# A change to a kernel

A Trainium2 kernel in raw Bass. Each change is traced through the code before it is run; then its result is given, and at the end why.

## The inputs

From the reference program:

~~~python
D_MODEL = 1024
BATCH = 1
SEQ = 512
DEPTH = 1
MEM_LEN = 256
RMS_EPS = 1e-6
RW_HEADS = 8
RW_HEAD_DIM = 64
RW_WIDTH = RW_HEADS * RW_HEAD_DIM
DECAY_LORA = 64
AAA_LORA = 64
LNX_EPS = 64e-5
L2_EPS = 1e-12
SW_HEADS = 8
SW_KV_HEADS = 2
SW_GROUP = SW_HEADS // SW_KV_HEADS
SW_HEAD_DIM = 64
SW_WIDTH = SW_HEADS * SW_HEAD_DIM
SW_KV_WIDTH = SW_KV_HEADS * SW_HEAD_DIM
WINDOW = 128
BLOCK = 128
ROPE_THETA = 10000.0
NEG_INF = -1e30
X_HEADS = 4
X_HEAD_DIM = 128
X_WIDTH = X_HEADS * X_HEAD_DIM
N_BRANCHES = 3
IN_SPLITS = (RW_WIDTH, RW_WIDTH, RW_WIDTH, DECAY_LORA, AAA_LORA, RW_WIDTH,
             SW_WIDTH, SW_KV_WIDTH, SW_KV_WIDTH, SW_WIDTH,
             X_WIDTH, X_WIDTH,
             N_BRANCHES * D_MODEL)
IN_WIDTH = sum(IN_SPLITS)
N_MEM = 256
A_HEADS = 8
HEAD_DIM = 64
A_WIDTH = A_HEADS * HEAD_DIM
IDX_HEADS = 4
IDX_DIM = 64
TOPK_MAX = 256
Q_BLOCK = 128
B_GROUPS = 8
B_WIDTH = D_MODEL - A_WIDTH
CONV_B_WIDTH = 31
MIX_WIDTH = A_WIDTH + B_WIDTH
D_FF = 2816
def setup_inputs(seed=0):
    out = dict(first_inputs(seed))
    for name, value in second_inputs(seed + 1).items():
        if name != "x":
            out[name + "_2"] = value
    return out
def setup_inputs(seed=0):
    import zlib
    import numpy as np
    out = dict(_drawn_inputs(seed))
    spreads = {}
    factors = {'mem_norm_g': 8.0,
     'w2': 3.443,
     'a0': 2.819,
     'k_k': 3.345,
     'lnx_g': 2.698,
     'lnx_b': 8.0,
     'q_norm_g': 8.0,
     'k_norm_g': 8.0,
     'sinks': 8.0,
     'xq_norm_g': 8.0,
     'xk_norm_g': 8.0,
     'norm_mix_g_2': 3.431,
     'conv_b_b_2': 3.574,
     'ln_b_g_2': 5.698,
     'ln_b_b_2': 7.142,
     'norm_cross_g_2': 8.0,
     'norm_mem_g_2': 8.0,
     'norm_ffn_g_2': 3.988,
     'ffn_conv_b_2': 6.032,
     'norm_final_g_2': 2.952}
    for name, (base, spread) in spreads.items():
        noise = np.random.default_rng([zlib.crc32(name.encode()), seed]).standard_normal(out[name].shape)
        drawn = base * np.exp(spread * noise) if base else spread * noise
        out[name] = __import__('jax').numpy.asarray(drawn.astype(out[name].dtype))
    for name, factor in factors.items():
        out[name] = (out[name] * factor).astype(out[name].dtype)
    return out
~~~

## The kernel

This version passes the check below. Parts that the changes do not touch are left out, as marked.

~~~python
import math
from contextlib import ExitStack
import numpy as np
import concourse.bass as bass
from concourse import mybir
P = 128
T = 512
NT = T // P
D = 1024
KD = D // P
M = 256
HD = 64
# ... lines 13 to 17 left out
SEL = NT - 1
RING = 4
PB = 8
MASKED = -1e30
TAKEN = -3.3e38
EXP_HALF = math.exp(-0.5)
LN_SHIFT = 30
# ... lines 25 to 42 left out
def constants():
# ... lines 44 to 48 left out
    row, col = i[:, None], i[None, :]
# ... lines 50 to 73 left out
    after = np.where(col > row, MASKED, 0.0)
# ... lines 75 to 80 left out
        self.sem, self.n = sem, 0
# ... lines 82 to 84 left out
def build(nc, xt, memt, mem2t, weights, cols_d, cst_d, wa2_d, pos_d, pos2_d, out_d):
# ... lines 86 to 90 left out
    ADD, SUB, MUL, MAX, MIN = ALU.add, ALU.subtract, ALU.mult, ALU.max, ALU.min
    with ExitStack() as ctx:
# ... lines 93 to 102 left out
        trig = sb("trig", [P, 2, T])
# ... lines 104 to 119 left out
        ya, yb, yc = take(4, T), take(4, T), take(4, T)
# ... lines 121 to 137 left out
        E = [xq[:, 0], xq[:, 1], xq[:, 2], xq[:, 3], km2[:, 0], km2[:, 1]]
# ... lines 139 to 179 left out
        pos2_raw = take(T)
        ang = take(2, T)
# ... lines 182 to 211 left out
        def col(name, i=0, n=1, of=cols):
            o, m = COLS[name]
            assert i + n <= m
            return of[:, o + i:o + i + n]
        def con(name, i=0, n=P):
            o, m = CST[name]
            return cst[:, o + i * n:o + (i + 1) * n]
# ... lines 219 to 222 left out
        cst_in, cols_in, wa2_in, pos_in, pos2_in, mem_in, mem2_in, out_done = (signal(n) for n in (
            "cst_in", "cols_in", "wa2_in", "pos_in", "pos2_in", "mem_in", "mem2_in", "out_done"))
# ... lines 225 to 230 left out
        halves, trig_ready = signal("halves"), signal("trig_ready")
# ... lines 232 to 234 left out
        lora_ready, decay_ready, exps_ready, head_done, rk_ready = (signal(n) for n in (
            "lora_ready", "decay_ready", "exps_ready", "head_done", "rk_ready"))
        th_ready, silu_done = signal("th_ready"), signal("silu_done")
# ... lines 238 to 244 left out
        merged_ready = signal("merged_ready")
# ... lines 246 to 260 left out
        sin_ready, decay_th, u_zero = (signal(n) for n in ("sin_ready", "decay_th", "u_zero"))
# ... lines 262 to 275 left out
        stage("attention fill", *[A8] * (4 + 4 + 8 + 4))
        QUARTERS = (("dve", 0), ("dve", 0), ("dve", 0), ("dve", 2 * KD))
        stage("gates", *[*QUARTERS, V4, V4] * len(GATES))
        GATE_SETS = len(GATES)
        GATE_PAIRS = 7 + 2 + 2
# ... lines 281 to 284 left out
        stage("w_out", *[("dve", 2 * KD)] * FAST)
# ... lines 286 to 302 left out
        def stage_groups(name, after):
            return groups[start[name]:start[after]]
        FILL1 = stage_groups("attention fill", "gates")
        CROSSKV = [(who, n or KD) for who, n in stage_groups("cross kv", "conv norm")]
        GATED = [("dve", 4), ("dve", 4), ("dve", 4), ("act", 2), ("dve", 4), ("dve", 4)] * GATE_SETS
        nblocks = sum(n for _, n in groups)
        assert nblocks == weights.shape[0] * PB, (nblocks, weights.shape)
        NPANEL = nblocks // PB
# ... lines 311 to 318 stand in the diff
        for q in range(GATE0, GATE0 + 24 * len(GATES), 48):
            for a, n in ((0, 8), (8, 4), (12, 8), (20, 4)):
# ... lines 321 to 336 left out
        for j in range(4):
            edges = [0, 2, 4, 6, 8, 10, 11] if j % 2 == 0 else [0, 1, 3, 5, 7, 9, 11]
            for a, b in zip(edges, edges[1:]):
                CHUNKS.append((j, a, b, len(source)))
# ... lines 341 to 343 left out
        for first in (GLU - 64, OUT2 + 32, OUT2 + 32 + 64):
            at = source.index(first)
            assert source[at:at + 64] == [*range(first, first + 64)]
            source[at:at + 64] = [first + KD * tile + b for tile in PAIRED for b in range(KD)]
        assert sorted(source) == [*range(nblocks)]
        panel_parts, panel_count = [], []
        for p in range(NPANEL):
            ids = source[p * PB:(p + 1) * PB]
            parts = [0] + [b for b in range(1, PB) if ids[b] != ids[b - 1] + 1 or ids[b] % PB == 0] + [PB]
            panel_parts.append([(a, b, ids[a] // PB, ids[a] % PB) for a, b in zip(parts, parts[1:])])
            panel_count.append(len(panel_parts[p]) + (panel_count[p - RING] if p >= RING else 0))
        last_user = []
        nb = 0
        for g, (_, n) in enumerate(groups):
            nb += n
            while len(last_user) < nb // PB:
                last_user.append((dense_done, g + 1))
# ... lines 361 to 373 left out
        FASTS = ("w_out", "cross q", "cross o")
        FIRST_SET = {"front sets": 0, "gates": 6, "gates a": 14, "w_out": 18, "cross q": 22, "cross o": 26}
# ... lines 376 to 393 left out
        def window_jobs():
            jobs = []
            for b in range(NT):
                k0 = max(b - 1, 0) * P
                nk = (b + 1) * P - k0
                for kv in range(2):
                    for u_ in range(2):
                        rows, pairs = slice(64 * u_, 64 * u_ + 64), slice(2 * kv, 2 * kv + 2)
                        score = [[(memq[rows, 2 * kv + i, tok(b)], skd[rows, kv, k0:k0 + nk])] for i in range(2)]
                        pv = [(lambda o, rows=rows: o[rows, 0:2 * P],
                               [(sv[:, k0 // P + s, kv * HD:kv * HD + HD], lambda pt, s=s: pt[:, 2 * s * P:2 * (s + 1) * P])
                                for s in range(nk // P)])]
                        mask = con("causal", 1) if b == 0 else con("band", 0, 2 * P)
                        head = COLS["sinks"][0] + 4 * kv + u_
                        jobs.append((nk, HD ** -0.5, score, mask, cols[:, head:head + 3:2], pv,
                                     lambda o, rows=rows: o[rows, 0:2 * P].rearrange("p (i t) -> p i t", i=2),
                                     yb[rows, pairs, tok(b)], yb[rows, pairs, tok(b)]))
            return jobs
        def memory_jobs():
            jobs = []
            for hd in range(4):
                for j in range(2):
                    score = [[(xq[:, hd, tok(2 * j + u_)], km[:, hd, :])] for u_ in range(2)]
                    pv = [(lambda o: o[:, 0:2 * P],
                           [(vm[:, s, tok(hd)], lambda pt, s=s: pt[:, 2 * s * P:2 * (s + 1) * P]) for s in range(2)])]
                    dst = yc[:, hd, tok(j, 2 * P)]
                    jobs.append((M, P ** -0.5, score, None, None, pv, lambda o: o[:, 0:2 * P], dst, dst))
            return jobs
        def sparse_jobs():
            jobs = []
            for b in range(NT):
                nk = (b + 1) * P
                mask = con("causal", 1) if b == 0 else sel[:, b - 1, 0:nk]
                n = 2 if b < 2 else 1
                for p0 in range(0, 4, n):
                    for u_ in range(2):
# ... lines 430 to 433 left out
                        jobs.append((nk, HD ** -0.5, score, mask, None, pv,
# ... lines 435 to 437 left out
        def cross_jobs():
            jobs = []
            for hd in range(4):
                for j in range(2):
# ... lines 442 to 445 left out
                    jobs.append((M, (2 * P) ** -0.5, score, None, None, pv,
# ... lines 447 to 455 left out
                j for j in (i - 4, i - 3) if paired_with(i - 4, first) and j < n]
        def taken_in(i, n, first):
# ... lines 458 to 465 stand in the diff
        POOL_TAPS = TAPS - 1 + SPLIT - 1
        def even_fills(i):
# ... lines 468 to 474 left out
        def _(pe):
# ... lines 476 to 660 left out
            def stream(list_of_srcs):
                for srcs in list_of_srcs:
                    yield from dense_pairs(srcs)
            def fill(work, pairs=1):
                for _ in range(pairs):
                    next(work, None)
            def finish(work):
                for _ in work:
                    pass
# ... lines 670 to 672 left out
            def dense_tokens_pairs(src, tiles, n=P, normed=False):
                o = dense_bank()
                w = [weight() for _ in range(KD)]
                for t in range(tiles):
                    for c in range(KD):
                        if normed and t == 0:
                            next_h()
                        last = mm(o[:, t * n:(t + 1) * n], src[:, c, tok(t)], w[c][:, 0:n], start=c == 0, stop=c == KD - 1)
                        if t == tiles - 1 and c == KD - 1:
                            end_group(last)
                        if c % 4 == 3:
                            yield
# ... lines 685 to 705 left out
            def norm_sums(ones, norms, tiles, n=T, first=0):
                for i in range(norms):
                    o = take_bank("a")
                    for c in range(tiles):
                        state["sq"] += 1
                        pe.wait_ge(sq_ready.sem, state["sq"])
                        s = slot(first + i * tiles + c)
                        last = mm(o[:, 0:n], ones, s[:, 0:n], start=c == 0, stop=c == tiles - 1)
                    a_done.inc(last)
            def norm_total():
                state["total"] += 1
                pe.wait_ge(total_ready.sem, state["total"])
                single("a", con("ones"), slot(0))
# ... lines 719 to 722 left out
            def attention(jobs, work=iter(()), fills=even_fills, inject={}, first=99):
                n = len(jobs)
                v_of = []
                v_of_jobs.append(v_of)
                def scores(js):
                    lists, lasts = [], []
                    for j in js:
                        nk, _, score, *_ = jobs[j]
                        v_of.append(state["v"])
                        o = take_bank("v")
                        lists.append([(o[:, u_ * nk:(u_ + 1) * nk], a, b, c == 0, c == len(parts) - 1)
# ... lines 734 to 738 left out
                def weighed(js):
                    lists, lasts = [], []
                    for j in js:
# ... lines 742 to 745 left out
                        lists.append([(view(o), vs, ps(pt), s == 0, s == len(parts) - 1)
# ... lines 747 to 751 left out
                for i in range(n + 3):
                    ready = weighed_in(i, n, first)
                    scores(scored_in(i, n, first))
                    fill(work, fills(i)[0])
                    if len(ready) == 2:
                        weighed(ready)
                    if 2 <= i <= n + 1:
# ... lines 759 to 764 left out
                        for s in range(nk // P):
                            for u_ in range(U):
                                last = nc.tensor.transpose(o[:, (U * s + u_) * P:(U * s + u_ + 1) * P],
                                                           pbuf[:, u_ * nk + s * P:u_ * nk + (s + 1) * P], con("ident"))
                        a_done.inc(last)
                    fill(work, fills(i)[1])
                    if len(ready) == 1:
                        weighed(ready)
                    fill(work, fills(i)[2])
                    for f in inject.get(i, ()):
                        f()
            hs = [h[:, c, :] for c in range(KD)]
# ... lines 777 to 790 left out
            single("a", con("ones"), mem_squares[:, 0, :], M)
            memory_keys(1)
            for n in range(4):
                for _ in dense_tokens_pairs(memg, 2, normed=n == 0):
# ... lines 795 to 797 left out
            work = plain_sets("front sets", 6)
            fill(work, 7 + 2)
            norm_sums(con("ones"), 2, 1, M)
            fill(work)
            norm_sums(con("ones"), 2, 1, M, first=2)
            fill(work, 4 + 7 + 2)
            norm_sums(con("ones"), 2, 1)
# ... lines 805 to 818 stand in the diff
            dense(h)
            work = stream([hs] * 20)
            pe.wait_ge(norm_applied.sem, 2 + 4 + 4)
            def decay_sums(i):
                pe.wait_ge(lora_ready.sem, 1)
                single("a", wa2[0:64, tok(i)], lwa[0:64, :])
                single("a", wa2[64:128, tok(i)], lwa[64:128, :])
            def bonus_sum(i):
                pe.wait_ge(rk_ready.sem, i + 1)
# ... lines 828 to 844 stand in the diff
            ybs, ycs = ([y[:, c, :] for c in range(4)] for y in (yb, yc))
            work = gate_stream(ybs, ycs)
# ... lines 847 to 849 left out
            for t in range(NT):
                for hb in range(2):
                    it = 2 * t + hb
                    heads = [(4 * hb + j, (4 * hb + j) // 2, 64 * (j % 2)) for j in range(4)]
                    def gram(o, slot_, lhs, rhs):
                        done = []
                        for j, (hd, i, p0) in enumerate(heads):
                            at = (2 * slot_ + j // 2) * P
                            done.append(mm(o[:, j % 2, at:at + P], lhs[p0:p0 + 64, i, tok(t)], rhs[p0:p0 + 64, i, tok(t)],
                                           start=True, stop=True))
                        return done[2:]
                    def chunk_gram(o, slot_, lhs, rhs):
                        done = []
                        for j, (hd, i, p0) in enumerate(heads):
# ... lines 864 to 868 left out
                            done.append(last)
# ... lines 870 to 884 left out
                    if it == 0:
                        pe.wait_ge(o_read.sem, gates_from)
                    fill(work, 2)
                    if hb == 0:
                        for src in (bb, kk, k, v):
                            o = take_bank("a")
                            for i in range(4):
                                last = nc.tensor.transpose(o[:, tok(i)], src[:, i, tok(t)], con("ident"))
                            a_done.inc(last)
                    for l in range(1, 6):
# ... lines 895 to 900 left out
                        fill(work)
                        if l == 1:
                            pe.wait_ge(gram_ready.sem, 3 * it + 2)
                            pe.wait_ge(tm_ready.sem, 4 * (t + 1))
                            o = take_bank("a")
                            vh = vT[:, 4 * hb * HD:4 * (hb + 1) * HD].rearrange("p (h d) -> p h d", h=4)
                            a_done.inc(chunk_products(o, AK, vh))
                        pe.wait_ge(y_ready.sem, n_ml)
                        pe.wait_ge(xt_ready.sem, n_ml + it)
# ... lines 910 to 913 left out
                        v_done.inc(chunk_products(o, YT, XT))
                        if l == 1:
# ... lines 916 to 926 stand in the diff
                    for j, (hd, i, p0) in enumerate(heads):
                        last = mm(o[p0:p0 + 64, (j // 2) * P:(j // 2 + 1) * P], WU[:, j, 0:HD], RB[:, tok(j)], start=True, stop=True)
# ... lines 929 to 954 left out
                    fill(work, 2)
                pe.wait_ge(mn_ready.sem, 2 * (t + 1))
                if t == NT - 1:
                    finish(work)
                    last_fill = plain_sets("gates a", 4)
                    pe.wait_ge(o_read.sem, state["o"])
                for c in range(2):
# ... lines 962 to 964 left out
                    if cc == 7:
                        fill(last_fill)
# ... lines 967 to 981 left out
            fill(last_fill)
            for i in range(4):
                pe.wait_ge(lnx_ready.sem, 1)
                single("v", con("head_ones"), rwy[:, i, :])
                fill(last_fill)
            fill(last_fill)
            pe.wait_ge(v_read.sem, state["v"])
            fill(last_fill, 2)
            bufs["lo"] = gn_sq
            norm_sums(con("head_ones"), 2, 1)
            fill(last_fill)
            norm_sums(con("head_ones"), 2, 1, first=2)
            bufs["lo"] = sq
            finish(last_fill)
            for j in range(8):
                if j == 0:
                    pe.wait_ge(norm_applied.sem, 2 + 8 + 5 + 4 + 4)
                if j == 2:
                    state["total"] += 1
                    pe.wait_ge(total_ready.sem, state["total"])
                    single("a", con("ones"), mem2_squares[:, 0, :], M)
# ... lines 1003 to 1008 left out
            fast_stage("w_out", merged, lambda: pe.wait_ge(merged_ready.sem, 4), lambda: pe.wait_ge(merged_ready.sem, 8))
            NA = 2 + 8 + 5 + 4 + 4
            dense_scaled(PAIRED)
            dense_tokens(h, NT, 68)
            work = stream([hs] * 12)
            pe.wait_ge(dense_dve.sem, reads("dve", start["index"] + 1))
            for i in range(2):
                single("v", con("rot2"), qi[:, i, :])
            fill(work, 2)
            pe.wait_ge(dense_act.sem, reads("act", start["index"] + 2))
            single("v", con("rot2"), kraw)
            fill(work, 2)
            pe.wait_ge(rope_done.sem, 6 + 3)
            for t in range(SEL):
                nk = (2 + t) * P
                for hd in range(4):
                    p0 = 64 * (hd % 2)
                    single("a", qi[p0:p0 + 64, hd // 2, tok(1 + t)], kid[p0:p0 + 64, 0:nk], nk)
                    fill(work, hd % 2)
            fill(work, 22)
# ... lines 1029 to 1053 left out
            work = cross_kv()
# ... lines 1055 to 1084 left out
            attention(cross_jobs(), inject={1: [lambda: pe.wait_ge(qc_ready.sem, 8)]})
# ... lines 1086 to 1160 left out
        def _(act):
# ... lines 1162 to 1169 left out
            def do(ins, sig=act_chain):
                sig.inc(ins)
                act.wait_ge(sig.sem, sig.n)
# ... lines 1173 to 1181 left out
            def norm_squares(srcs, n=T, scales=None, after=None, first=0, applied=None):
                act.wait_ge(norm_applied.sem, st["norm"] if applied is None else applied)
                for i, s in enumerate(srcs, first):
                    if after is not None:
                        act.wait_ge(dense_dve.sem, after + i + 1)
                    do(fn(slot(i)[:, 0:n], s, ACT.Square, scale=1.0 if scales is None else scales[i]),
                       sq_ready if after is None else square_ready)
            def norm_rinv(cnt, ln_scale, eps, out_bias="zero", n=T, refined=False, first=0, between=None):
                for i in range(first, first + cnt):
                    o = a_in()
                    if refined:
                        do(fn(mean_square(i)[:, 0:n], o[:, 0:n], ACT.Identity, bias=eps, scale=ln_scale))
                    do(fn(slot(i)[:, 0:n], o[:, 0:n], ACT.Ln, bias=eps, scale=ln_scale), a_read)
                if between is not None:
                    between()
                for i in range(first, first + cnt):
                    do(fn(slot(i)[:, 0:n], slot(i)[:, 0:n], ACT.Exp, bias=col(out_bias), scale=-0.5), rinv_ready)
                st["norm"] += cnt
# ... lines 1200 to 1205 left out
            def silu_in(dst):
                o = dense_in()
                n = st["th"]
                if n >= 2:
                    act.wait_ge(silu_done.sem, n - 1)
                do(fn(dst, o[:, :], ACT.Copy, scale=0.5))
                do(fn(thz[:, n % 2], o[:, :], ACT.Tanh, scale=0.5), th_ready)
                dense_act_inc()
                st["th"] += 1
# ... lines 1215 to 1219 left out
            def raw_tile(n):
                o = dense_in()
                if n >= 2:
                    act.wait_ge(raw_used.sem, n)
                do(fn(raw[:, n % 2, 1:T + 1], o[:, :], ACT.Copy), raw_ready)
                dense_act_inc()
# ... lines 1226 to 1230 left out
            def read_through(reading, stage_, pairs):
                while reading["done"] < through(stage_, pairs):
                    if stage_[reading["done"]][0] == "act":
                        reading["todo"].pop(0)()
                    reading["done"] += 1
            def attention(jobs, stage_=(), todo=(), fills=even_fills, before={}, first=99):
                n = len(jobs)
                v_of = v_of_jobs.pop(0)
                reading = {"done": 0, "todo": list(todo)}
                for i in range(n + 2):
                    read_through(reading, stage_, issued(fills, i - 2))
                    if i in before:
                        before[i]()
                    if i < n:
                        nk, scale, score, mask, sinks, *_ = jobs[i]
                        st["p"] += 1
                        act.wait_ge(bias_ready.sem, st["p"])
                        s = (st["p"] - 1) % 4
                        sbuf = bufs["att"][0][:, s]
                        raw_scores = sbuf
                        if mask is None:
                            act.wait_ge(v_done.sem, v_of[i] + 1)
                            raw_scores = bank[2 + v_of[i] % 2]
                        for u_ in range(len(score)):
                            if sinks is not None:
                                do(fn(small[:, s, 6 + u_:7 + u_], sinks[:, u_:u_ + 1], ACT.Exp, bias=small[:, s, 2 + u_:3 + u_], scale=1.0))
                            do(fn(sbuf[:, u_ * nk:(u_ + 1) * nk], raw_scores[:, u_ * nk:(u_ + 1) * nk], ACT.Exp,
                                  bias=small[:, s, 2 + u_:3 + u_], scale=scale, accum_out=small[:, s, 4 + u_:5 + u_]),
                               exp_done if u_ == len(score) - 1 else act_chain)
                    if i >= 2:
                        nk, _, score, *_ = jobs[i - 2]
                        o = a_in()
                        st["pt"] += 1
                        if st["pt"] > 2:
                            act.wait_ge(o_done.sem, st["pt"] - 2 + (i >= 4 and paired_with(i - 4, first)))
                        w = len(score) * nk
                        do(fn(bufs["att"][1][:, (st["pt"] - 1) % 2, 0:w], o[:, 0:w], ACT.Copy), pt_ready)
                        a_read_inc()
                        read_through(reading, stage_, issued(fills, i - 1) + fills(i)[0])
                read_through(reading, stage_, 4 * len(stage_))
# ... lines 1271 to 1295 left out
            norm_rinv(1, 1.0 / D, col("eps6"))
# ... lines 1297 to 1299 left out
            norm_rinv(4, 1.0 / P, col("eps6"), n=M, refined=True)
            act.wait_ge(trig_ready.sem, 1)
            do(fn(trig[:, :, :], trig[:, :, :], ACT.Sin), sin_ready)
# ... lines 1303 to 1307 left out
            norm_rinv(4, 1.0 / P, col("eps6"), refined=True)
            def silu_of(n):
                if n >= 2:
                    act.wait_ge(silu_done.sem, n - 1)
# ... lines 1312 to 1319 left out
            norm_rinv(2, 1.0 / HD, col("eps6"), refined=True)
# ... lines 1321 to 1324 left out
            norm_rinv(2, 1.0 / HD, col("eps6"), refined=True, first=2)
            norm_rinv(1, 1.0 / HD, col("eps6"), refined=True, first=4)
            nc.scalar.preload_act_table_set("exp_and_others")
            copy_dense(sv, dense_in()[:, :].rearrange("p (s d) -> p s d", s=NT))
            act.wait_ge(raw_used.sem, 1)
            raw_tile(0)
            def kk_squares():
                act.wait_ge(raw_used.sem, 1 + 1)
# ... lines 1333 to 1341 stand in the diff
                o = a_in()
                do(fn(E[0], o[:, :], ACT.Tanh, bias=col("w0", i, of=half), scale=0.5), decay_th)
                a_read_inc()
                o = a_in()
                do(fn(E[5], o[:, :], ACT.Tanh, bias=col("a0", i, of=half), scale=0.5), decay_th)
                a_read_inc()
            def decay_exps(i):
                act.wait_ge(decay_ready.sem, i + 1)
                do(fn(E[1], E[2], ACT.Exp))
# ... lines 1351 to 1362 stand in the diff
            reading = {"done": 0, "todo": [gate] * GATE_SETS}
            act.wait_ge(o_read.sem, 24)
            for t in range(NT):
                for hb in range(2):
                    it = 2 * t + hb
                    read_through(reading, GATED, GATE_PAIRS * it)
                    if hb == 0:
# ... lines 1370 to 1376 left out
                    for l in range(1, 6):
# ... lines 1378 to 1380 left out
                        if l == 1:
                            o = a_in()
                            do(fn(aT[:, 4 * hb:4 * hb + 4, HD:P], o[:, 0:4 * HD].rearrange("p (h d) -> p h d", h=4), ACT.Copy), av_ready)
                            a_read_inc()
                        read_through(reading, GATED, GATE_PAIRS * it + 1 + l)
                    o = a_in()
                    if it:
                        act.wait_ge(mn_ready.sem, it)
                    do(fn(WU, o[:, :].rearrange("p (h d) -> p h d", h=4), ACT.Copy), wu_ready)
                    a_read_inc()
                    read_through(reading, GATED, GATE_PAIRS * it + 7)
            read_through(reading, GATED, GATE_PAIRS * GATE_SETS)
# ... lines 1393 to 1407 left out
                    do(fn(slot(i), x[:, tile, :], ACT.Square), square_ready)
            bufs.update(att=(SP2, PT2), sq=sq_hi2)
# ... lines 1410 to 1421 stand in the diff
                if i >= 2:
                    act.wait_ge(u_ready.sem, i - 1)
# ... lines 1424 to 1480 left out
            attention(sparse_jobs(), CROSSKV,
# ... lines 1482 to 1489 left out
            norm_squares([x[:, i, :] for i in range(KD)], after=reads("dve", start["w_out_2"] - 1))
# ... lines 1491 to 1494 left out
            attention(cross_jobs())
# ... lines 1496 to 1498 left out
            norm_rinv(1, 1.0 / D, col("eps6"))
# ... lines 1500 to 1528 left out
        def _(dve):
# ... lines 1530 to 1537 left out
            def do(ins, sig=dve_chain):
                sig.inc(ins)
                dve.wait_ge(sig.sem, sig.n)
# ... lines 1541 to 1543 left out
            def tt(out, a, b, op, sig=dve_chain):
                do(V.tensor_tensor(out, a, b, op), sig)
# ... lines 1546 to 1562 left out
            def read_through(reading, stage_, pairs):
                while reading["done"] < through(stage_, pairs):
                    f = reading["todo"].pop(0)
                    if f is not None:
                        f()
                    reading["done"] += 1
# ... lines 1569 to 1586 left out
            def angles(src, name, sig, which, raw_=tmp[:, 0], out=trig):
                dve.wait_ge(src.sem, 16)
                copy(tmp[:, 1], raw_.bitcast(i32))
                if which:
                    dve.wait_ge(rope_done.sem, 6)
                ts1(tmp[:, 1], tmp[:, 1], col(name), MUL)
                for c in range(2):
                    ts(tmp[:, 2], tmp[:, 1], 1 / (2 * math.pi), 0.25 * c, MUL, ADD)
                    ts(tmp[:, 2], tmp[:, 2], ROUND, ROUND, ADD, SUB)
                    a = tmp[:, 1]
                    for part in TWO_PI:
                        stt(tmp[:, 3], tmp[:, 2], -part, a, MUL, ADD)
                        a = tmp[:, 3]
                    if c:
                        ts1(tmp[:, 3], tmp[:, 3], col("half_pi"), ADD)
                    ts(out[:, c], tmp[:, 3], math.pi - 4e-7, -math.pi + 4e-7, MIN, MAX, sig if c else dve_chain)
# ... lines 1603 to 1648 left out
            def attention(jobs, stage_=(), todo=(), fills=even_fills, after={}, first=99):
                n = len(jobs)
                reading = {"done": 0, "todo": list(todo)}
# ... lines 1652 to 1730 left out
            def operand_sums(t1, t2, t3, t4, b11, b12, b21, b22, sig):
                tt(t1, b12, b11, SUB)
                tt(t2, b22, t1, SUB)
                tt(t4, b21, t2, SUB)
                tt(t3, b22, b12, SUB, sig)
            def weight_sums(out, a11, a12, a21, a22):
                tt(out[0], a21, a22, ADD, wsum_ready)
                tt(out[1], out[0], a11, SUB, wsum_ready)
                tt(out[2], a11, a21, SUB, wsum_ready)
                tt(out[3], a12, out[1], SUB, wsum_ready)
# ... lines 1741 to 1743 left out
            def fast_weights(name, n, parts=range(4)):
                g = start[name] + n * (6 if name == "gates" else 1)
                if n >= 2 and name != "gates":
                    dve.wait_ge(dense_done.sem, g - 1)
                a, b = (panel(group_panel(g) + i) for i in range(2))
                a11, a12, a21, a22 = a[:, 0:4], a[:, 4:8], b[:, 0:4], b[:, 4:8]
                out = [o.rearrange("p (a b) -> p a b", a=4) for o in set_sums(name, n)]
                for i in parts:
                    l, r_, op = ((a21, a22, ADD), (out[0], a11, SUB), (a11, a21, SUB), (a12, out[1], SUB))[i]
                    tt(out[i], l, r_, op, wsum_ready)
# ... lines 1754 to 1775 left out
            fast_weights("front sets", 0)
            early, late_ = ([h[:, c0:c0 + 4, t0:t0 + HT] for c0 in (0, 4)] for t0 in (0, HT))
            tt(t_h[0], late_[0], early[0], SUB, t_ready)
            tt(t_h[2], late_[1], late_[0], SUB, t_ready)
            tt(t_h[1], late_[1], t_h[0], SUB, t_ready)
            tt(t_h[3], early[1], t_h[1], SUB, t_ready)
            fast_weights("front sets", 1)
            plain_take("front sets", 0, xq[:, 0:2, :])
            angles(pos_in, "freq", trig_ready, 0)
            fast_weights("front sets", 2)
# ... lines 1786 to 1789 left out
            fast_weights("front sets", 3)
            for n in range(2):
                plain_take("front sets", 2 + n, yc[:, 2 * n:2 * n + 2, :])
                fast_weights("front sets", 4 + n)
# ... lines 1794 to 1802 left out
            dve.wait_ge(sin_ready.sem, 1)
            mixed = []
            def shifted(n):
                dve.wait_ge(raw_ready.sem, n + 1)
                cur, prev = raw[:, n % 2, 1:T + 1], raw[:, n % 2, 0:T]
                dst, m = MIXED[n]
# ... lines 1809 to 1821 stand in the diff
                dve.wait_ge(cst_in.sem, 16)
                do(V.tensor_tensor_scan(E[1], con("restart", 0, T), E[0], 0.0, MUL, ADD))
                sums = E[1].rearrange("p (c t) -> p c t", t=C)
# ... lines 1825 to 1832 stand in the diff
                stt(E[0], r[:, i, :], col("r_k", i), k[:, i, :], MUL, MUL, rk_ready)
                tt(bb[:, i, :], kk[:, i, :], E[5], MUL)
            def decay_apply(i):
                assert 8 + i in mixed
                dve.wait_ge(exps_ready.sem, i + 1)
                stt(kk[:, i, :], kk[:, i, :], -1.0, E[3], MUL, MUL)
                tt(bb[:, i, :], bb[:, i, :], E[4], MUL)
                tt(k[:, i, :], k[:, i, :], E[4], MUL)
                tt(r[:, i, :], r[:, i, :], E[1], MUL)
# ... lines 1842 to 1862 stand in the diff
                a, b = halves_of(dense_in())
                copy(c21, a)
                tt(c11, c21, b, ADD, dense_dve)
# ... lines 1866 to 1878 left out
            def gated(n, i):
                if i and n + 1 < GATE_SETS:
                    fast_weights("gates", n + 1)
# ... lines 1882 to 1887 left out
            reading = {"done": 0, "todo": [f for n in range(GATE_SETS) for f in (
                first_quarter, second_quarter, third_quarter, last_quarter,
                lambda n=n: gated(n, 0), lambda n=n: gated(n, 1))]}
            dve.wait_ge(silu_done.sem, 12)
            fast_weights("gates", 0)
# ... lines 1893 to 1907 left out
            incl = mask4(con("inclT"))
            def chunk4(name, i=0):
                return con(name, i, C).unsqueeze(1).unsqueeze(1).broadcast_to([P, 2, 2, C])
# ... lines 1911 to 1915 left out
            for t in range(NT):
                for hb in range(2):
                    it = 2 * t + hb
                    read_through(reading, GATED, GATE_PAIRS * it)
                    o = v_pair()
                    if it:
                        dve.wait_ge(ml_ready.sem, 5 * it)
                    tt(g4(AB), chunk_product(o, 0), chunk4("strictC"), MUL, gram_ready)
                    if it:
                        dve.wait_ge(wu_ready.sem, it)
# ... lines 1926 to 1934 left out
                    for l in range(1, 6):
# ... lines 1936 to 1947 left out
                        read_through(reading, GATED, GATE_PAIRS * it + 2 + l)
                    rs = r[:, 2 * hb:2 * hb + 2, tok(t)]
# ... lines 1950 to 1952 left out
                    copy(rwy[:, 2 * hb:2 * hb + 2, tok(t)], o[:, 0:2 * P].rearrange("p (i t) -> p i t", i=2), v_read)
                    o = v_in()
                    eye64 = con("ident64", 0, HD).unsqueeze(1).broadcast_to([P, 4, HD])
                    tt(tmp[:, 1, 0:4 * HD].rearrange("p (q d) -> p q d", q=4), o[:, 0:4 * HD].rearrange("p (q d) -> p q d", q=4), eye64, ADD, v_read)
                    mt = MT[:, :, 2 * hb * HD:2 * (hb + 1) * HD]
                    copy(mt, tmp[:, 1, 0:4 * HD].rearrange("p (c d) -> p c d", c=2))
# ... lines 1959 to 1965 stand in the diff
                    if cc:
                        o = v_in()
# ... lines 1968 to 1971 left out
                            tt(tmp[:, 2, 0:4 * HD], o[:, 0:4 * HD], NN[:, c], ADD, v_read)
                            src = tmp[:, 2, 0:4 * HD]
# ... lines 1974 to 1979 stand in the diff
            for i in range(4):
                o = v_in()
                stt(rwy[:, i, :], o[:, :], -1.0 / HD, rwy[:, i, :], MUL, ADD, v_read)
                signal_now(lnx_ready)
            fast_weights("gates a", 1)
            plain_take("gates a", 0, gates_a[:, 0:2, :])
            bufs["lo"] = gn_sq
            for i in range(4):
                if i == 2:
                    fast_weights("gates a", 2)
                ri = rinv_in(i)
                stt(tmp[:, 0], rwy[:, i, :], col("lnx_g", i), ri, MUL, MUL)
                stt(tmp[:, 0], tmp[:, 0], col("lnx_b", i), bonus[:, i, :], ADD, ADD)
                tt(ya[:, i, :], tmp[:, 0], ya[:, i, :], MUL, norm_applied)
# ... lines 1994 to 2000 stand in the diff
            plain_take("gates a", 3, gates_a[:, 6:8, :])
            def fast_operand(src, k, n=1):
# ... lines 2003 to 2007 left out
                if k < 4:
                    tt(t1, part(k, 1), part(k, 0), SUB, operand_ready if last else dve_chain)
                else:
                    tt(t2, part(k, 1), t1, SUB)
                    tt(t3, part(k, 1), part(k - 4, 1), SUB)
                    tt(t4, part(k, 0), t2, SUB, operand_ready if last else dve_chain)
# ... lines 2014 to 2031 left out
            def fast_add(name, scale, gain, between={}):
                for n in range(FAST):
# ... lines 2034 to 2040 left out
                    if n + 2 < FAST:
                        fast_weights(name, n + 2)
# ... lines 2043 to 2046 left out
            for j in range(8):
                dve.wait_ge(gates_th.sem, j // 2 + 1)
                o = dense_in()
# ... lines 2050 to 2057 stand in the diff
                if j < split:
                    o = bank[2 + j]
                stt(x[:, j, :], o[:, :], s, x[:, j, :], MUL, ADD, dense_dve)
# ... lines 2061 to 2074 left out
                        norm_applied if i == KD - 1 else dve_chain)
            for i in range(4):
                dve.wait_ge(x_in[i].sem, 2 * 16)
# ... lines 2078 to 2083 stand in the diff
                rope(qi[:, i, :], qi[:, i, :])
            dve.wait_ge(dense_act.sem, reads("act", start["index"] + 2))
            rope_keys()
            dve.wait_ge(dense_act.sem, reads("act", start["index"] + 3))
            for t in range(NT):
                ts1(vwi[:, t, HD:HD + 4], vwi[:, t, HD:HD + 4], 0.5, MUL)
            for t in range(SEL):
# ... lines 2091 to 2099 left out
                tt(sc[:, t, nk - P:nk], sc[:, t, nk - P:nk], con("causal", 1), ADD)
# ... lines 2101 to 2139 left out
            after = {t: (lambda t=t: selected(t)) for t in range(SEL)}
            after.update({i: (lambda i=i: conv_taps(4 if i < 16 else 3)) for i in range(SEL, 25)})
            attention(sparse_jobs(), CROSSKV, [None] * 16, sparse_fills, after, first=0)
            assert st["tap"] >= len(rest)
# ... lines 2144 to 2146 left out
            for j in range(KD):
# ... lines 2148 to 2150 left out
                if j == 5:
                    fast_weights("cross q", 0)
# ... lines 2153 to 2155 left out
            fast_weights("cross q", 1)
            ri = rinv_in(0)
            for n in range(FAST):
# ... lines 2159 to 2161 left out
                if n + 2 < FAST:
                    fast_weights("cross q", n + 2)
            signal_now(norm_applied)
            after = {i: (lambda i=i: fast_weights("cross o", i // 4, [i % 4])) for i in range(8)}
            after[5] = lambda: (fast_weights("cross o", 1, [1]), fast_operand(oc, 0, 2))
            after[7] = lambda: (fast_weights("cross o", 1, [3]), fast_operand(oc, 2, 2))
            after[9] = lambda: fast_operand(oc, 4, 2)
            after[11] = lambda: fast_operand(oc, 6, 2)
            attention(cross_jobs(), after=after)
# ... lines 2171 to 2300 left out
        def _(pool):
            G = nc.gpsimd
            def do(ins, sig=pool_chain):
                sig.inc(ins)
                pool.wait_ge(sig.sem, sig.n)
# ... lines 2306 to 2314 left out
            for t in range(NT):
                for hb in range(2):
                    pool.wait_ge(gram_ready.sem, 3 * (2 * t + hb) + 1)
# ... lines 2318 to 2325 left out
            pool.dma_start(pos2_raw.bitcast(i32), pos2_d).then_inc(pos2_in.sem, 16)
# ... lines 2327 to 2363 left out
def kernel(**inputs):
# ... lines 2365 to 2367 left out
    def tiles(m):
# ... lines 2369 to 2396 left out
    stream = np.concatenate([p.reshape(-1, P, P) for p in parts])
# ... lines 2398 to 2439 left out
~~~

## The check

Each version is built for the chip and then run in the instruction-level simulator with its race detector on. The run must end, and the outputs must be finite and agree with the reference within bounds. A version can fail by a data race, a semaphore race, a deadlock, NaN or inf, wrong values, a read of memory that it has not written, or a refusal by the build. The simulator fills memory that was never written with NaN and refuses most reads of bytes that still belong to an earlier tile. The race detector takes semaphore waits and drains, with what follows from them, as order. Queue order serves between TensorE's matmuls and transposes, except in the row-tile case below; on another engine it does not order a compute instruction's write after an earlier compute instruction's read, whatever the distance. It also counts as data races, when nothing orders them, two engines on one PSUM bank and 32-partition quadrant, reads included; two matmuls from different row tiles of one tiling mode into one bank and quadrant; and two Pool instructions in which different Q7 cores both read or both write the same 16 partitions, the cores being counted from each operand's start partition. A wait on an engine's compute instruction covers its earlier compute instructions. Most reads of SBUF or PSUM bytes last written under another tensor's name are refused, padding included.

## Change 1, to the kernel above

~~~diff
--- before.py
+++ after.py
@@ -311,8 +311,8 @@
         GLU, FRONT, OUT2_CONV, OUT2 = 696, 760, 952, 984
         QKV, XQ, YB, YC, YA, LWA, K_, R_, V_ = (KD * g for g in (8, 14, 18, 22, 26, 30, 31, 35, 39))
         source = [*range(QKV), *range(XQ, YB), *range(YC, YA), *range(QKV, XQ), *range(LWA, K_),
-                  *range(YB, YC), *range(K_, R_)]
-        for i in range(4):
+                  *range(K_, R_), *range(R_, R_ + KD), *range(YB, YC), *range(V_, V_ + KD)]
+        for i in range(1, 4):
             source += [*range(R_ + KD * i, R_ + KD * (i + 1)), *range(V_ + KD * i, V_ + KD * (i + 1))]
         source += range(YA, LWA)
         GATE0 = V_ + 4 * KD
@@ -458,8 +458,11 @@
             return [j for j in (i - 4,) if 0 <= j < first and j < n] + [
                 j for j in (i - 5, i - 4) if paired_with(i - 5, first) and j < n]
         v_of_jobs = []
-        KK_AT = 13
-        DECAY_AT = (13, 17, 19, 22)
+        KK_AT = 8
+        KK_TILES = {9: (0, 1, 2), 10: (3,)}
+        TANH_AT = (11, 17, 20, 23)
+        KEYS_AT = (13, 18, 21, 24)
+        APPLY_AT = (15, 19, 22, 25)
         MIXED = [(lwa, 12)] + [(k[:, i, :], 4 + i) for i in range(4)] + [
             (dst[:, i, :], m + i) for i in range(4) for dst, m in ((r, 0), (v, 8))]
         SPLIT = 14
@@ -805,14 +808,15 @@
             fill(work)
             norm_sums(con("ones"), 2, 1, first=2)
             fill(work, 4 + 7 + 4)
+            finish(work)
+            work = stream([hs])
+            fill(work, 2)
             pe.wait_ge(cst_in.sem, 16)
             norm_sums(con("head_ones"), 2, 1)
             finish(work)
-            work = stream([hs])
-            fill(work, 3)
+            work = dense_tokens_pairs(h, NT)
+            fill(work, 2)
             norm_sums(con("head_ones"), 2, 1, first=2)
-            finish(work)
-            work = dense_tokens_pairs(h, NT)
             fill(work, 4)
             norm_sums(con("head_ones"), 1, 1, first=4)
             finish(work)
@@ -828,17 +832,12 @@
                 single("v", con("head_ones"), E[0])
             inject = {i: [] for i in range(99)}
             for i in range(4):
-                inject[DECAY_AT[i] + 2].append(lambda i=i: bonus_sum(i))
-                if i:
-                    inject[DECAY_AT[i]].append(lambda i=i: decay_sums(i))
+                inject[APPLY_AT[i]].append(lambda i=i: bonus_sum(i))
+                inject[TANH_AT[i] - 1].append(lambda i=i: decay_sums(i))
             def rotated():
                 pe.wait_ge(rope_done.sem, 6)
-            def first_decay():
-                norm_sums(con("head_ones"), 4, 1)
-                decay_sums(0)
             inject[7].append(rotated)
-            assert KK_AT == DECAY_AT[0]
-            inject[KK_AT].append(first_decay)
+            inject[KK_AT].append(lambda: norm_sums(con("head_ones"), 4, 1))
             pe.wait_ge(wa2_in.sem, 16)
             attention(memory_jobs() + window_jobs(), work, inject=inject, first=8)
             finish(work)
@@ -916,11 +915,12 @@
                             o = take_pair("o")
                             for last in gram(o, 0, k, r):
                                 o_done.inc(last)
+                    fill(work)
                     pe.wait_ge(xt_ready.sem, n_ml + it + 1)
                     pe.wait_ge(av_ready.sem, it + 1)
                     o = take_bank("a")
                     a_done.inc(chunk_products(o, XT, aT[:, 4 * hb:4 * hb + 4, :], P))
-                    fill(work, 2)
+                    fill(work)
                     pe.wait_ge(wu_ready.sem, it + 1)
                     pe.wait_ge(gram_ready.sem, 3 * it + 3)
                     o = take_bank("v")
@@ -1333,9 +1333,10 @@
                 do(fn(lwa[0:64, :], lwa[0:64, :], ACT.Tanh), lora_ready)
                 act.wait_ge(raw_used.sem, 1 + 5)
                 norm_squares([k[:, i, :] for i in range(4)], scales=[col("k_k", i) for i in range(4)])
+            def kk_rinv():
+                norm_rinv(4, 2.0 ** LN_SHIFT, col("kk_eps"), "kk_bias")
             def decay_tanh(i):
                 if i == 0:
-                    norm_rinv(4, 2.0 ** LN_SHIFT, col("kk_eps"), "kk_bias")
                     act.wait_ge(halves.sem, 1)
                 else:
                     act.wait_ge(head_done.sem, i)
@@ -1351,12 +1352,13 @@
                 do(fn(E[4], E[2], ACT.Exp, scale=-1.0))
                 do(fn(E[3], E[3], ACT.Exp))
                 do(fn(gexp[:, i, 0:7], gexp[:, i, 0:7], ACT.Exp), exps_ready)
-            before = {KK_AT: kk_squares}
+            before = {KK_AT: kk_squares, KK_AT + 1: kk_rinv}
             for i in range(4):
-                before[DECAY_AT[i] + 1] = lambda i=i: decay_tanh(i)
-                before[DECAY_AT[i] + 2] = lambda i=i: decay_exps(i)
+                before[TANH_AT[i]] = lambda i=i: decay_tanh(i)
+                before[TANH_AT[i] + 1] = lambda i=i: decay_exps(i)
             attention(memory_jobs() + window_jobs(), FILL1,
-                      [lambda n=n: silu_in(yb[:, n]) for n in range(4)] + [lambda n=n: raw_tile(n) for n in range(1, 13)] +
+                      [lambda n=n: raw_tile(n) for n in range(1, 6)] + [lambda n=n: silu_in(yb[:, n]) for n in range(4)] +
+                      [lambda n=n: raw_tile(n) for n in range(6, 13)] +
                       [lambda n=n: silu_in(ya[:, n]) for n in range(4)], before=before, first=8)
             act.wait_ge(head_done.sem, 4)
             act.wait_ge(silu_done.sem, 12)
@@ -1410,12 +1412,11 @@
             o = a_in()
             do(fn(mem2_squares[:, 0, :], o[:, 0:M], ACT.Ln, bias=col("eps6"), scale=1.0 / D), a_read)
             do(fn(mem2_squares[:, 0, :], mem2_squares[:, 0, :], ACT.Exp, bias=col("zero"), scale=-0.5), rinv_ready)
-            act.wait_ge(merged_ready.sem, 8)
-            act.wait_ge(trig_ready.sem, 2)
-            do(fn(trig[:, :, :], ang[:, :, :], ACT.Sin), sin_ready)
             added_squares(0)
             st["norm"] += 1
             norm_rinv(1, 1.0 / D, col("eps6"))
+            act.wait_ge(trig_ready.sem, 2)
+            do(fn(trig[:, :, :], ang[:, :, :], ACT.Sin), sin_ready)
             copy_dense(kraw, dense_in()[:, :])
             copy_dense(vwi, dense_in()[:, 0:NT * 68].rearrange("p (t d) -> p t d", t=NT))
             def glu_gate(i):
@@ -1809,13 +1810,12 @@
                 tt(tmp[:, 2], prev, cur, SUB)
                 stt(dst, tmp[:, 2], col("mu", m), cur, MUL, ADD, raw_used)
                 mixed.append(m)
-            def kk_apply():
-                for i in range(4):
+            def kk_apply(tiles):
+                for i in tiles:
                     ri = rinv_in(i)
                     ts1(tmp[:, 0], ri, 1e12, MIN)
                     stt(kk[:, i, :], k[:, i, :], col("k_k", i), tmp[:, 0], MUL, MUL, norm_applied)
             def decay_sums(i):
-                assert {4 + i, i} <= set(mixed)
                 dve.wait_ge(decay_th.sem, 2 * i + 1)
                 half_decay = -0.5 * EXP_HALF
                 ts(E[0], E[0], half_decay, half_decay, MUL, ADD)
@@ -1825,8 +1825,10 @@
                 tt(gexp[:, i, 0:7], sums[:, 0:7, C - 1], sums[:, 0:7, C // 2 - 1], SUB)
                 tt(gexp[:, i, 0:7], gexp[:, i, 0:7], sums[:, 1:8, C // 2 - 1], ADD)
                 tt(E[2].rearrange("p (c t) -> p c t", t=C), sums, sums[:, :, C // 2 - 1:C // 2].broadcast_to([P, T // C, C]), SUB)
+                tt(E[3], E[2], E[0], SUB, decay_ready)
+            def decay_keys(i):
+                assert {4 + i, i} <= set(mixed)
                 dve.wait_ge(decay_th.sem, 2 * i + 2)
-                tt(E[3], E[2], E[0], SUB, decay_ready)
                 ts(E[5], E[5], 0.5, 0.5, MUL, ADD)
                 ts(tmp[:, 0], E[5], -1.0, col("k_a", i), ADD, MUL)
                 stt(k[:, i, :], tmp[:, 0], 1.0, k[:, i, :], ADD, MUL)
@@ -1842,21 +1844,21 @@
                 o = v_in()
                 tt(bonus[:, i, :], o[:, :], v[:, i, :], MUL, v_read)
                 signal_now(head_done)
-            def first_decay():
-                kk_apply()
-                decay_sums(0)
             after = {}
             for i in range(4):
                 after[1 + i] = lambda i=i: rope_query(i)
-                after[DECAY_AT[i] + 1] = lambda i=i: decay_sums(i)
-                after[DECAY_AT[i] + 2] = lambda i=i: decay_apply(i)
+                after[TANH_AT[i]] = lambda i=i: decay_sums(i)
+                after[KEYS_AT[i]] = lambda i=i: decay_keys(i)
+                after[APPLY_AT[i]] = lambda i=i: decay_apply(i)
             for s in range(2):
                 after[5 + s] = lambda s=s: rope_key(s)
-            after[KK_AT + 1] = first_decay
-            after[10] = lambda: dve.wait_ge(silu_done.sem, 8)
+            for i, tiles in KK_TILES.items():
+                after[i] = lambda tiles=tiles: kk_apply(tiles)
+            after[12] = lambda: dve.wait_ge(silu_done.sem, 8)
             shifted(0)
             dve.wait_ge(silu_done.sem, 4)
-            attention(memory_jobs() + window_jobs(), FILL1, [None] * 4 + [lambda n=n: shifted(n) for n in range(1, 13)] + [None] * 4,
+            attention(memory_jobs() + window_jobs(), FILL1, [lambda n=n: shifted(n) for n in range(1, 6)] + [None] * 4 +
+                      [lambda n=n: shifted(n) for n in range(6, 13)] + [None] * 4,
                       after=after, first=8)
             c11, c12, c21, c22 = (gate_out.rearrange("p a b -> p (a b)")[:, HT * i:HT * (i + 1)] for i in range(4))
             def first_quarter():
@@ -1959,7 +1961,8 @@
                     o = v_in()
                     copy(NN[:, :, 2 * hb * HD:2 * (hb + 1) * HD], o[:, 0:4 * HD].rearrange("p (c d) -> p c d", c=2), v_read)
                     signal_now(mn_ready)
-                    read_through(reading, GATED, GATE_PAIRS * it + 9)
+                    if hb == 0 or t == NT - 1:
+                        read_through(reading, GATED, GATE_PAIRS * it + 9)
                 for c in range(2):
                     cc = 2 * t + c
                     src = NN[:, c]
@@ -1974,6 +1977,7 @@
                     if cc < 7:
                         tt(St[:, (cc + 1) % 2].rearrange("p (i d) -> p i d", i=4), src.rearrange("p (i d) -> p i d", i=4),
                            gexp[:, :, cc:cc + 1].broadcast_to([P, 4, HD]), MUL, state_ready)
+                read_through(reading, GATED, GATE_PAIRS * (2 * t + 1) + 9)
             read_through(reading, GATED, GATE_PAIRS * GATE_SETS)
             signal_now(lnx_ready)
             fast_weights("gates a", 0)
@@ -1994,7 +1998,6 @@
             bufs["lo"] = sq
             plain_take("gates a", 1, gates_a[:, 2:4, :])
             fast_weights("gates a", 3)
-            angles(pos2_in, "freq2", trig_ready, 1, pos2_raw, ang)
             plain_take("gates a", 2, gates_a[:, 4:6, :])
             for i in range(KD):
                 add_square(i, of=mem2_squares)
@@ -2050,8 +2053,7 @@
                 stt(tmp[:, 0], gates_a[:, j, :], 1.0, o[:, :], ADD, MUL, dense_dve)
                 tt(merged[:, j, :], tmp[:, 0], partial[j], ADD, merged_ready)
                 fast_operand(merged, j)
-                if j == 5:
-                    fast_weights("w_out", 0)
+            fast_weights("w_out", 0)
             fast_weights("w_out", 1)
             def add_tile(j, s=1.0, split=0):
                 o = dense_in()
@@ -2078,6 +2080,7 @@
             fast_add("w_out", 0.5, "norm_mix_g", {0: mem2_norm})
             for s in range(4):
                 do(V.memset(u[:, s, 0:TAPS - 1], 0.0), u_zero if s == 3 else dve_chain)
+            angles(pos2_in, "freq2", trig_ready, 1, pos2_raw, ang)
             scaled_start(qi[:, 0], qi[:, 1])
             dve.wait_ge(sin_ready.sem, 2)
             for i in range(2):
~~~

### Trace

1. The diff, in order.
   - Weight order: K (4 tiles) and R0 move ahead of YB, then V0, then R/V pairs 1 to 3.
   - Schedule: `KK_AT`, `KK_TILES`, `TANH_AT`, `KEYS_AT` and `APPLY_AT` replace `DECAY_AT`.
   - PE front: fills move around the head-norm sums.
   - PE attention: injections move (`a` and `v` banks).
   - PE recurrence: one fill moves ahead of the XT product.
   - ACT: `kk_rinv` is split off, the todo list is reordered, and the second Sin moves after the w_out norm, losing its `merged_ready` wait.
   - DVE: kk and decay work is split; the `silu_done` wait moves from 10 to 12; one `+9` read-through moves; `angles` and `fast_weights("w_out", 0)` move later.

2. Does the weight order match its consumers? After LWA the blocks are K0..K3, R0, YB×4, V0, R1, V1, R2, V2, R3, V3, YA×4, which is 5+4+7+4 = 20 tiles. ACT reads `raw_tile` 1..5, four silus into yb, `raw_tile` 6..12, four into ya, also 20. DVE pops 5 shifted, 4 None, 7 shifted, 4 None. `MIXED` indices are 1..4 k, 5 r0, 6 v0, 7 r1, 8 v1. They match. The block set is unchanged, so `sorted(source)` holds. Silus keep numbers 4..11 for `thz` and `silu_done`.

3. Are the tiles mixed in time for the asserts? v0 stays the tenth stage tile in both orders and `decay_apply(0)` stays at 15. r1 and v1 stay eleventh and twelfth, still needed at 18 and 19. The third head moves from 20/21 to 21/22, the fourth from 23/24 to 24/25. r0 is now fifth and needed at 13. No assert gets tighter.

4. Can `kk_squares` at ACT index 8 deadlock? It waits for `raw_used` 6, the base 1 plus shifted 0..4. Shifted 4 reads k3, stage tile index 3, four tiles or 16 of the 80 pairs (`read_through(reading, stage_, 4 * len(stage_))`). ACT has read `issued(fills, 6)` by then. The body of `even_fills` is left out. The `mixed` assert at 15 needs 40 pairs by then, near three per index, so about 21 are available against 16. `raw_tile(4)` needs only `raw_used` 4. No cycle shows.

5. Bank order around kk. PE runs the transposes of index 8, then `norm_sums`, then index 9. ACT squares before index 8's reads, takes the `a` copy of index 8, then runs `kk_rinv` before index 9's copy. The orders agree. The sums beyond the free banks need `a_read`, and ACT reaches `kk_rinv` with nothing further from PE. DVE's `kk_apply` at 9 needs only those rinv results. Slots were last read by the head norms, before attention, and `norm_squares` waits for `norm_applied`.

6. Decay head 0. PE injects two `a` banks at 10; ACT takes them at 11 before its own copy. DVE sums at 11, ACT exponentials at 12, DVE keys at 13, bonus and apply at 15. E[0] is `xq[:, 0]`; memory jobs 0..7 read xq in scores up to about index 7, and ACT writes E[0] only after `a_done` of later matmuls, which covers them. `tt(E[3], E[2], E[0], SUB, decay_ready)` needs only E[0], guarded by `decay_th` 2i+1. Keys wait for 2i+2 before E[5]. ACT's exponentials touch E[1] to E[4] and gexp, while keys touch E[0], E[5], `tmp[:, 0]`, r, kk, k and bb, so they are disjoint. `k` is rewritten at 13, after `kk_apply` at 9 and 10.

7. Middle and last heads. `inject[19]` holds bonus 1 then decay sums 2; `inject[22]` bonus 2 then sums 3. Bonus i waits for `rk_ready` i+1 from keys at 18, 21, 24, before 19, 22, 25. Tanh 1..3 at 17, 20, 23 wait for `head_done` 1..3 from applies at 15, 19, 22. The next E[0] write therefore follows the bonus read through `v_in` and `head_done`.

8. Does the `silu_done` wait at 12 come too late, or block? Window jobs 8 and 9 are the first to touch yb. By the printed lines of `taken_in`, a pair starting at 8 is taken at i = 13, so 12 is early enough. The wait needs yb's last silu, stage index 8, which is 36 pairs. ACT at index 12 reads up to `issued(11)` plus a fill, about 37 at three a step. The margin is small and the rate is in omitted lines; the v0 assert agrees with it.

9. PE front. The stream tile and the token tiles are now issued further ahead of the head sums. Front sets are read by DVE, and the next two groups take a dense bank each. ACT reads the key tile only after PE finishes it, which now happens before the `first=2` sums, so that dependency loosens. ACT's precise lines are left out.

10. Recurrence fill. `GATED` gives pair ends 2, 4, 6, 7, 9, 11. Pairs used before the moved fill are 2+5 = 7, so it starts the fifth group. With alternating dense banks it reuses the third group's bank, read by DVE in the l=4 pass (`+2+l` = 6). DVE's read of the fourth group, in the l=5 pass, is not needed. Total fills remain 11.

11. The `+9` read. For hb = 1 and t < 3 it follows the cc loop. PE's pairs 10 and 11 need the fourth group's bank, which DVE reads at `+7`; the fifth group's bank is first needed in the next iteration. DVE's cc loop needs only the two products PE issues after its fill. For t = 3 the early call runs and the second finds nothing. No cycle.

12. Merge and w_out. `fast_weights` keeps set order 0, 1, so `wsum_ready` counts hold; PE needs set 0 only after `merged_ready`. ACT still finishes `added_squares(0)` behind DVE's residual adds, which follow every merged write, so the removed `merged_ready` wait is covered.

13. Second Sin. DVE reaches `angles` after `fast_add`, whose rinv ACT produces before its `trig_ready` 2 wait. DVE then waits for `sin_ready` 2 after `scaled_start`, while PE supplies that bank. ACT's next dense read, kraw, follows Sin. No circular wait. `ang` and `pos2_raw` come from `take`; what shares their bytes later is left out.

14. Forecast: the riskiest new access is the earlier ACT write of E[0] over xq, closed by the `a_done` wait behind the memory scores. The tightest wait is step 8, met by the reads ACT makes at index 12. Nothing printed fails, and omitted aliasing is the remaining risk, so a pass is expected.

Verdict before the run: it passes the check (chance of passing: 77 in 100).

### Result

The version passed the check. It also gave the right result on a Trainium2 chip.

## Why change 1 passed

A near version deadlocked:

~~~text
DeadlockException: Deadlock detected!
simulate(): machine quiescent with 22 timeline(s) still parked — deadlock:
  Core 0: DVE waits for PE, PE waits for DVE.
  Core 0: DVE is stuck at I-10794 (TensorTensor, kernel.py:1546): vbank_done (Sem119) is 160 and must be >= 161. PE I-3630 (Matmult, kernel.py:972) would add 1, but comes 12 instructions after I-3617, where PE is stuck; 43 more instructions would add to it.
  Core 0: PE is stuck at I-3617 (Matmult, kernel.py:566): dense_read_by_dve (Sem118) is 54 and must be >= 55. DVE I-10798 (TensorScalarPtr, kernel.py:1552) would add 1, but comes 2 instructions after I-10794, where DVE is stuck; 62 more instructions would add to it.
[cut]
~~~

From that version to this one:

~~~diff
--- before.py
+++ after.py
@@ -1962,5 +1962,5 @@
                     copy(NN[:, :, 2 * hb * HD:2 * (hb + 1) * HD], o[:, 0:4 * HD].rearrange("p (c d) -> p c d", c=2), v_read)
                     signal_now(mn_ready)
-                    if hb == 0:
+                    if hb == 0 or t == NT - 1:
                         read_through(reading, GATED, GATE_PAIRS * it + 9)
                 for c in range(2):
~~~

The place that could most easily have broken is the end of the gate stream at t = 3. `if hb == 0 or t == NT - 1:` keeps it right.

For hb = 1 and t < 3 the change moves DVE's `GATE_PAIRS * it + 9` read behind the `cc` loop. This is safe: PE issues both `cc` products before the next iteration's first `fill(work, 2)`, the first fill that needs the fifth group's bank (if dense banks alternate in pairs; the bank lines are left out).

At t = 3 PE calls `finish(work)`, opens `last_fill` and, under `if cc == 7:`, runs `fill(last_fill)` inside the `cc` loop. That new group wants a bank whose gate group DVE would not yet have read if the read stood behind the loop there too.

The near version had only `if hb == 0:`. Its message shows PE stuck at I-3617 on `dense_read_by_dve` (54, needs 55), and DVE at I-10794 on `vbank_done` (160, needs 161), to be raised by PE's I-3630. The 55th read is I-10798, behind the `cc` wait in DVE's order. That I-3617 belongs to the `cc == 7` fill is likely; the message does not name the call.

The deciding rule comes from the code and the message: each queue is in order, so two waits whose increments lie behind each other never end. The early read at t = 3 puts DVE's increment before its `cc` wait.

The trace in hindsight. The forecast was right. Step 11 decided it only partly. Its account of t < 3 holds: pair ends 2, 4, 6, 7, 9, 11 recount correctly, and the fifth group's bank is next wanted in the following iteration. For t = 3 it only records that the early call runs, and never names the `cc == 7` fill that makes the call necessary. Step 14 named E[0] over xq as the riskiest access instead.

Step 4's rate of about three pairs per index, step 8's figure of about 37, step 9's dense reads and step 10's bank alternation rested on left-out lines. The pass settles the doubts about deadlock in steps 4, 8 and 9, and step 14's doubt about aliasing as far as the checker sees it.

To carry over. When a bank-freeing read moves behind a loop of cross-engine waits, trace the last trip separately: check whether the other engine starts its next stream's fill inside that loop, and which read that fill waits for.
